# A change to a kernel

A Trainium2 kernel in Tile. Each change is traced through the code before it is run; then its result is given, and at the end why.

## The inputs

From the reference program:

~~~python
D_MODEL = 1024
BATCH = 1
SEQ = 1024
DEPTH = 1
FFN_HIDDEN = 2816
FFN_RESIDUAL_WEIGHT = 0.5
MLA_HEADS = 8
MLA_NOPE_DIM = 64
MLA_ROPE_DIM = 32
MLA_V_DIM = 64
Q_LORA_RANK = 192
KV_LORA_RANK = 128
ROPE_THETA = 10000.0
MAX_POS_OFFSET = 1024
FOX_HEADS = 8
FOX_HEAD_DIM = 64
FOX_WIDTH = FOX_HEADS * FOX_HEAD_DIM
FOX_BF_MIN = 1.0
FOX_BF_MAX = 6.0
MLA_WIDTH = MLA_HEADS * MLA_V_DIM
Q_BLOCK = 128
RMS_EPS = 1e-6
IN_SPLIT_SIZES = (Q_LORA_RANK, KV_LORA_RANK, MLA_ROPE_DIM,
                  FOX_WIDTH, FOX_WIDTH, FOX_WIDTH, FOX_HEADS,
                  D_MODEL, D_MODEL)
IN_WIDTH = sum(IN_SPLIT_SIZES)
kernel_name = "hybrid_mla_fox_macaron_gated"
_drawn_inputs = setup_inputs
def setup_inputs(seed: int = 0) -> dict:
    key = jax.random.key(seed)
    ks = iter(jax.random.split(key, 40))
    f32 = jnp.float32
    def w(shape, fan_in):
        return jax.random.normal(next(ks), (DEPTH,) + shape, f32) * (fan_in ** -0.5)
    def gain(*shape):
        return 1.0 + 0.02 * jax.random.normal(next(ks), (DEPTH,) + shape, f32)
    x = jax.random.normal(next(ks), (BATCH, SEQ, D_MODEL), f32)
    offsets = jax.random.randint(next(ks), (BATCH, 1), 0, MAX_POS_OFFSET, dtype=jnp.int32)
    positions = (offsets + jnp.arange(SEQ, dtype=jnp.int32)[None, :]).astype(jnp.int32)
    return {
        "x": x,
        "positions": positions,
        "ffn1_norm": gain(D_MODEL),
        "ffn1_w_gate": w((D_MODEL, FFN_HIDDEN), D_MODEL),
        "ffn1_w_up": w((D_MODEL, FFN_HIDDEN), D_MODEL),
        "ffn1_w_down": w((FFN_HIDDEN, D_MODEL), FFN_HIDDEN),
        "mix_norm": gain(D_MODEL),
        "w_in": w((D_MODEL, IN_WIDTH), D_MODEL),
        "mla_q_lat_norm": gain(Q_LORA_RANK),
        "mla_w_qb": w((Q_LORA_RANK, MLA_HEADS * (MLA_NOPE_DIM + MLA_ROPE_DIM)), Q_LORA_RANK),
        "mla_kv_lat_norm": gain(KV_LORA_RANK),
        "mla_w_kvb": w((KV_LORA_RANK, MLA_HEADS * (MLA_NOPE_DIM + MLA_V_DIM)), KV_LORA_RANK),
        "mla_q_nope_gain": gain(MLA_NOPE_DIM),
        "mla_q_rope_gain": gain(MLA_ROPE_DIM),
        "mla_k_nope_gain": gain(MLA_NOPE_DIM),
        "mla_k_rope_gain": gain(MLA_ROPE_DIM),
        "fox_q_gain": gain(FOX_HEAD_DIM),
        "fox_k_gain": gain(FOX_HEAD_DIM),
        "fox_b_f": jax.random.uniform(next(ks), (DEPTH, FOX_HEADS), f32, FOX_BF_MIN, FOX_BF_MAX),
        "w_branch_mla": w((MLA_WIDTH, D_MODEL), MLA_WIDTH),
        "w_branch_fox": w((FOX_WIDTH, D_MODEL), FOX_WIDTH),
        "b_gate": 0.02 * jax.random.normal(next(ks), (DEPTH, 2, D_MODEL), f32),
        "w_o": w((D_MODEL, D_MODEL), D_MODEL),
        "ffn2_norm": gain(D_MODEL),
        "ffn2_w_gate": w((D_MODEL, FFN_HIDDEN), D_MODEL),
        "ffn2_w_up": w((D_MODEL, FFN_HIDDEN), D_MODEL),
        "ffn2_w_down": w((FFN_HIDDEN, D_MODEL), FFN_HIDDEN),
    }
def setup_inputs(seed=0):
    import zlib
    import numpy as np
    out = dict(_drawn_inputs(seed))
    spreads = {}
    factors = {'ffn1_norm': 6.41,
     'mix_norm': 8.0,
     'mla_q_lat_norm': 8.0,
     'mla_kv_lat_norm': 8.0,
     'mla_q_nope_gain': 8.0,
     'mla_q_rope_gain': 8.0,
     'mla_k_nope_gain': 8.0,
     'mla_k_rope_gain': 8.0,
     'fox_q_gain': 8.0,
     'fox_k_gain': 8.0,
     'b_gate': 35.22,
     'ffn2_norm': 7.414}
    for name, (base, spread) in spreads.items():
        noise = np.random.default_rng([zlib.crc32(name.encode()), seed]).standard_normal(out[name].shape)
        drawn = base * np.exp(spread * noise) if base else spread * noise
        out[name] = __import__('jax').numpy.asarray(drawn.astype(out[name].dtype))
    for name, factor in factors.items():
        out[name] = (out[name] * factor).astype(out[name].dtype)
    return out
~~~

## The kernel

This version passes the check below. Parts that the changes do not touch are left out, as marked.

~~~python
from contextlib import contextmanager
import numpy as np
import concourse.bass as bass
import concourse.tile as tile
from concourse import mybir
from concourse.masks import make_causal_mask, make_identity, make_upper_triangular
F32 = mybir.dt.float32
F32R = mybir.dt.float32r
BF16 = mybir.dt.bfloat16
F16 = mybir.dt.float16
I32 = mybir.dt.int32
AF = mybir.ActivationFunctionType
ALU = mybir.AluOpType
AX = mybir.AxisListType
P = 128
T = 1024
NT = T // P
D = 1024
KD = D // P
# ... lines 20 to 22 left out
HEADS = 8
HD = 64
RD = 32
RH = RD // 2
# ... lines 27 to 32 left out
HALF = 512
# ... lines 34 to 36 left out
C_FQ = QLAT + KVLAT + RD
C_FK = C_FQ + HEADS * HD
C_FV = C_FK + HEADS * HD
C_FL = C_FV + HEADS * HD
C_GM = C_FL + HEADS
C_GF = C_GM + D
class Parts:
    def __init__(self, tiles, per):
        self.tiles, self.per = tiles, per
    def at(self, k, s=slice(None)):
        return self.tiles[k // self.per][:, k % self.per, s]
    def rows(self, k, n, s=slice(None)):
        return self.tiles[k // self.per][:, k % self.per:k % self.per + n, s]
class Layer:
# ... lines 51 to 56 left out
        self.opn = 0
        self.blocks, self.product_of = {}, []
    def psa(self, name="psa"):
        return self.ps.tile([P, 1024], F32, tag="a", bufs=2, name=name)
    def psb(self, name="psb"):
        return self.ps.tile([P, 512], F32, tag="b", bufs=3, name=name)
    def psg(self, name="psg"):
        return self.ps.tile([P, 512], F32, tag="g", bufs=1, name=name)
# ... lines 65 to 67 left out
    def slot(self, tag, dt=F32, n=2048):
        bufs = {"u": 8, "v": 4, "act": 4, "wd": 4}[tag]
        return self.big.tile([P, n], dt, tag=tag, bufs=bufs, name="s_" + tag)
    def parts(self, tag, rows, per, dt=F32, n=2048):
        tags = [tag] * (rows // per) if isinstance(tag, str) else tag
        return Parts([self.slot(t, dt, n).rearrange("p (k n) -> p k n", k=per) for t in tags], per)
# ... lines 74 to 86 left out
    def rsqrt1(self, ss, inv_n, engine=None):
# ... lines 88 to 92 left out
        nc.scalar.activation(y, ss, AF.Abs_reciprocal_sqrt, bias=self.eps, scale=inv_n)
# ... lines 94 to 100 left out
        last = traced[-1] if n else None
# ... lines 102 to 115 left out
    def follow(self, name):
        self.tc.add_manual_dep(
            self.nc.cur_bb.bb.instructions[-1], name,
            mybir.DependencyInfo(mybir.DependencyClass.NoSync, mybir.DependencyReason.DATA),
            reason="follow",
        )
# ... lines 122 to 126 left out
    def split_sb(self, hi, lo, src, scale=None, after=()):
        if scale is None:
            self.nc.scalar.copy(hi, src)
            self.nc.vector.tensor_tensor(out=lo, in0=src, in1=hi, op=ALU.subtract)
        else:
            self.nc.scalar.activation(hi, src, AF.Copy, scale=scale)
            if after:
                self.follow(after[0])
            self.nc.vector.scalar_tensor_tensor(
                out=lo, in0=src, scalar=scale, in1=hi, op0=ALU.mult, op1=ALU.subtract
            )
            if after:
                self.follow(after[1])
    def pow2(self, m, k, cols, other=None, engine=None):
        v = (engine or self.nc.vector).tensor_scalar
        n = m.shape[1]
        e, s, inv = (cols[:, c * n:(c + 1) * n] for c in range(3))
        v(out=e, in0=m, scalar1=2.0 ** -100, scalar2=None, op0=ALU.max)
        ei = e.bitcast(I32)
        v(out=ei, in0=ei, scalar1=0x7F800000, scalar2=None, op0=ALU.bitwise_and)
        unit = 2.0 ** 23
        v(out=s.bitcast(I32), in0=ei, scalar1=-1.0, scalar2=(k + 254) * unit, op0=ALU.mult, op1=ALU.add)
        v(out=inv.bitcast(I32), in0=ei, scalar1=-k * unit, scalar2=None, op0=ALU.add)
        if other is not None:
            v(out=inv, in0=inv, scalar1=other, scalar2=None, op0=ALU.mult)
        return s, inv
    def latest(self, engine):
        return next(i.name for i in reversed(self.nc.cur_bb.bb.instructions) if i.engine == engine)
    def spread_max(self, stat, n, m, ps=None):
        each = ps is not None
        if not each:
            ps = self.psb("mx")
        last = self.latest(mybir.EngineType.PE)
        for k in range(n):
            self.nc.tensor.matmul(
                ps[:, k * P:(k + 1) * P], lhsT=stat[:, k:k + 1].broadcast_to([P, P]), rhs=self.ident,
                start=True, stop=True,
            )
            self.follow(last)
        ps = ps[:, :n * P]
        if each:
            ps = ps.rearrange("p (a n) -> p a n", a=n)
        self.nc.vector.tensor_reduce(out=m, in_=ps, op=ALU.max, axis=AX.X)
    def plain(self, loads, norm, engine=None):
        nc = self.nc
        st = self.sm.tile([P, 6], F32, tag="bst", bufs=2, name="bst")
        flat = lambda w: w.rearrange("p k n -> p (k n)")
        box = {}
        def sums():
            last = self.latest(mybir.EngineType.Activation)
            for k, w in enumerate(loads):
                nc.scalar.activation(
                    self.spare[:, :512].bitcast(BF16), flat(w), AF.Abs, accum_out=st[:, k:k + 1]
                )
                self.follow(last)
# ... lines 182 to 192 left out
                h, l = (self.ring.tile([P, 2, KD, P], F16, tag=t, bufs=2, name=t) for t in ("whi", "wlo"))
# ... lines 194 to 202 left out
        box.update(sums=sums, biggest=biggest, spread=spread, hi=hi, lo=lo)
# ... lines 204 to 208 left out
                tc.tile_pool(name="big", bufs=1) as self.big, \
                tc.tile_pool(name="ring", bufs=1) as self.ring, \
                tc.tile_pool(name="dram", bufs=1, space=bass.MemoryType.DRAM) as self.dram, \
                tc.tile_pool(name="ps", bufs=1, space=bass.MemoryType.PSUM) as self.ps:
            self.layer()
    def layer(self):
        src = self.i["x"][0]
        x = self.parts("v", NT, 2)
        tags = dict(t1="wd", t2="v", t3="wd", t4="v", w="act", e=("u", "u", "u"), spare="wd", pre="wd")
        norm = self.norm_begin(x, None, ("u", "u"), raw="v", sums=tags)
        self.load_x(x, src, range(1))
        head = self.slot("wd")
        row, small = head[0:1, :D + 16], head[:, D:D + KD]
        self.nc.sync.dma_start(row[:, :D], self.i["ffn1_norm"][0:1, :])
        self.nc.sync.dma_start(small, self.i["ffn1_norm"][0].rearrange("(p k) -> p k", k=KD))
        self.load_x(x, src, range(1, 4))
# ... lines 225 to 232 stand in the diff
            if t < 0:
                mix["g"] = self.gain("mix_norm")
                mix["s"] = self.mix_s
                self.scale_gain(mix)
                lat["w"] = self.in_weights("lat", None)
                return
            parts = self.norm_parts(mix, t)
            parts[0]()
            held.append(parts[1:])
            if t >= 1:
                for f in held.pop(0):
                    f()
            if t == 5:
                lat["mark"] = [self.latest(e) for e in (mybir.EngineType.Activation, mybir.EngineType.DVE)]
# ... lines 247 to 253 stand in the diff
        self.constants2()
        for parts in held:
            for f in parts:
                f()
        for t in range(NT - 2, NT):
            self.lat_tile(lat["w"], mix, t)
# ... lines 260 to 266 stand in the diff
        self.load_x(x, self.xd, range(NT))
        ws.append(self.wo_weights(1, "v"))
        tags = dict(t1="v", t2="u", t3="v", t4="u", w="u", e=("wd", "wd", "act"), spare="v", pre="v")
        norm2 = self.norm_begin(x, self.gain("ffn2_norm"), ("act", "wd"), spill=self.xd2, raw="u", sums=tags)
        self.gain_scale(norm2)
        self.scale_gain(norm2)
        p0, p1 = (self.plain([l[0] for l in self.ffn_loads("ffn2", j)], norm2) for j in range(2))
# ... lines 274 to 284 left out
        banks = self.first_half(norm2, p0)
        self.spare = self.slot(tags["spare"])
        pending = self.ffn_up(norm2, "ffn2", p0, p1, banks, tags, {}, True)
# ... lines 288 to 297 left out
        steps = lambda t: self.norm_steps(norm, t, nc.gpsimd if t else None)
# ... lines 299 to 306 left out
            rows = norm["rows"] = [self.psb("gb") for _ in range(2)]
# ... lines 308 to 368 left out
        both = lambda t: [n[t][c]() for c in "qs"]
# ... lines 370 to 390 left out
    def constants(self):
        nc = self.nc
        c = self.cst
# ... lines 394 to 400 stand in the diff
        d = self.dram
        self.xd = d.tile([T, D], F32, name="xd")
        self.xd2 = d.tile([T, D], F32, name="xd2")
        self.actd = [d.tile([2, P, T], F32, name=f"actd{k}") for k in range(2)]
# ... lines 405 to 408 left out
        self.gd = d.tile([2, KD, P, T], F32, name="gd")
# ... lines 410 to 416 left out
    def constants2(self):
# ... lines 418 to 435 left out
        self.bg = c.tile([P, 2, KD], F32, name="bg")
# ... lines 437 to 440 left out
    def load_x(self, x, src, tiles, after=None):
        for t in tiles:
            self.nc.sync.dma_start(x.at(t), src[t * P:(t + 1) * P, :])
            if after is not None:
                self.follow(after)
    def gain(self, name):
# ... lines 447 to 455 stand in the diff
        self.nc.vector.tensor_reduce(
            out=cols[:, col:col + 1], in_=small, op=ALU.max, axis=AX.X, apply_absolute_value=True
        )
        return cols
    def gain_scale(self, st, cols=None):
# ... lines 461 to 474 left out
    def norm_parts(self, st, t):
        f = self.norm_steps(st, t)
        def scale():
            f["q"]()
# ... lines 479 to 486 stand in the diff
        hi, lo = st["hi"], st["lo"]
        if t % 4 == 0:
            for l in (hi, lo):
                per, n = (4, 2048) if st["dt"] is F32R else (8, 4096)
                l.append(self.parts(st["tags"][t // 4], KD, per, st["dt"], n))
# ... lines 492 to 496 left out
        box = {}
        rows = lambda a, k: a[:, k:k + 4, :]
        def square():
            if st["spill"] is not None:
                nc.sync.dma_start(st["spill"][t * P:(t + 1) * P, :], xt)
            ss = self.sm.tile([P, 1], F32, tag="ss", bufs=4, name="ss")
# ... lines 503 to 507 left out
        def scale():
            if "y" not in box:
                box["y"] = self.ring.tile([P, D], F32, tag="y", bufs=2, name="y")
            for k, g in enumerate(st.get("rows", (st["g"],))):
                c = slice(k * 512, k * 512 + g.shape[1])
                nc.vector.scalar_tensor_tensor(
                    out=box["y"][:, c], in0=xt[:, c], scalar=box["r"], in1=g, op0=ALU.mult, op1=ALU.mult
                )
        def transpose():
            ps = box["ps"] = self.psa().rearrange("p (k n) -> p k n", k=KD)
# ... lines 518 to 523 stand in the diff
                if not late:
                    nc.scalar.copy(o, a)
                else:
                    nc.scalar.activation(o, a, AF.Copy, scale=st["s"])
        def raw():
# ... lines 529 to 538 stand in the diff
                if not late:
                    nc.vector.tensor_tensor(out=o, in0=a, in1=b, op=ALU.subtract)
                else:
                    nc.vector.scalar_tensor_tensor(
                        out=o, in0=a, scalar=st["s"], in1=b, op0=ALU.mult, op1=ALU.subtract
                    )
        return dict(q=square, s=scale, t=transpose, h=high, r=raw, l=low)
    def col_load(self, pieces):
        nc = self.nc
        st = self.ring.tile([P, 8, P], F32, tag="stg", bufs=2, name="stg")
        k0 = 0
        for src in pieces:
# ... lines 551 to 554 left out
    def col_split(self, loaded, low=None, scale=None):
        st, k0 = loaded
        dt = F32R if scale is None else F16
        hi = self.ring.tile([P, 8, P], dt, tag="whi", bufs=2, name="whi")
        lo = self.ring.tile([P, 8, P], dt, tag="wlo", bufs=2, name="wlo")
# ... lines 560 to 565 left out
        (low or nc.vector).tensor_tensor(out=lo[:, :k0], in0=st[:, :k0], in1=hi[:, :k0], op=ALU.subtract)
# ... lines 567 to 576 left out
        ps = self.psa()
# ... lines 578 to 590 left out
        total, high, low, every = self.token_sums(norm)
# ... lines 592 to 596 left out
        stats, scales = {}, {}
        def out(n, pg, pu):
            s = slice(n * HALF, (n + 1) * HALF)
            a = self.ring.tile([P, HALF], F32, tag="y" if n == 0 else "atp", bufs=2, name="a0")
            nc.scalar.activation(a, pg, AF.Silu, scale=p0["inv"])
            nc.vector.scalar_tensor_tensor(out=a, in0=pu, scalar=p0["inv"], in1=a, op0=ALU.mult, op1=ALU.mult)
            nc.sync.dma_start(dst[0][:, s], a)
# ... lines 604 to 646 left out
            nc.vector.scalar_tensor_tensor(out=a, in0=p3, scalar=p1["inv"], in1=a, op0=ALU.mult, op1=ALU.mult)
# ... lines 648 to 654 left out
    def up_tiles(self, norm, name, tags, loads, stats, scales, sumd):
        box = {}
        self.injobs = self.in_jobs()
        def tile(j, ops, tok, finish, mid):
# ... lines 659 to 678 left out
            def extra():
# ... lines 680 to 682 left out
                if name == "ffn1":
                    load, n, values = self.injobs
                    if 0 < k <= n + 1:
                        last = self.latest(mybir.EngineType.DVE)
                        col = 1663 + k if k <= n else 1701
                        self.nc.vector.tensor_reduce(
                            out=self.spare[:, col:col + 1], in_=box.pop("in"), op=ALU.max, axis=AX.X,
                            apply_absolute_value=True,
                        )
                        self.follow(last)
                    if 0 <= k <= n:
                        box["in"] = load(k, self.slot("u")) if k < n else values(self.slot("u"))
                    if k == 4:
                        self.nc.sync.dma_start(
                            self.spare[:, 1692:1700], self.i["mix_norm"][0].rearrange("(p k) -> p k", k=KD)
                        )
# ... lines 699 to 707 stand in the diff
                if 0 <= k < KT:
                    box["down"] = self.down_load(name, k, self.slot(tags["pre"]))
                if k == KT:
                    self.down = [self.down_scale(0, self.psb("mx"))]
# ... lines 712 to 729 left out
    def act_sums(self, a, b, dst, last=False):
        sums = (
            (a[:, 2], a[:, 0], a[:, 1], ALU.subtract), (a[:, 3], a[:, 1], b[:, 1], ALU.add),
            (b[:, 2], a[:, 3], a[:, 0], ALU.subtract), (b[:, 3], b[:, 0], b[:, 2], ALU.subtract),
        )
        behind = [self.latest(e) for e in (mybir.EngineType.Pool, mybir.EngineType.SP)] if last else None
# ... lines 736 to 743 left out
    def token_sums(self, norm):
        v = self.nc.vector.tensor_tensor
        hi, lo = norm["hi"], norm["lo"]
        quarter = lambda k, n: (hi[n].rows(4 * k, 4), lo[n].rows(4 * k, 4))
        b11, b21 = (quarter(k, 0) for k in range(2))
        b12, b22 = norm["raw"].tiles
        new, src = {}, {}
        half = lambda e: slice(None) if e is None else slice(e * 256, (e + 1) * 256)
        def dest(k):
            if k not in new:
                both = self.parts(norm["sums"][f"t{k}"], 2 * KD // 2, 8, F16, 4096)
                new[k] = [both.rows(0, 4), both.rows(4, 4)]
            return new[k]
        def high(k, e=None):
            s = half(e)
            self.nc.scalar.copy(dest(k)[0][:, :, s], src[k, e])
        def low(k, e=None):
            s = half(e)
            v(out=dest(k)[1][:, :, s], in0=src[k, e], in1=dest(k)[0][:, :, s], op=ALU.subtract)
        def total(k, e=None):
            s = half(e)
            if k == 3:
                t = src[k, e] = self.ring.tile([P, 4, 256], F32, tag="atp", bufs=2, name="t3")
                v(out=t, in0=b22[:, :, s], in1=b12[:, :, s], op=ALU.subtract)
            elif k == 1:
                t = src[k, e] = b12[:, :, s]
# ... lines 770 to 781 stand in the diff
    def pair_load(self, name, j, tag):
        w = self.slot(tag).rearrange("p (a k n) -> p a k n", a=2, k=KD)
        for a, which in enumerate(("gate", "up")):
# ... lines 785 to 787 left out
    def pair_stat(self, w):
# ... lines 789 to 794 left out
        last = self.latest(mybir.EngineType.Activation)
# ... lines 796 to 798 left out
    def l1(self, src, col):
        n = src.shape[1]
        last = self.latest(mybir.EngineType.Activation)
# ... lines 802 to 812 left out
        first = 1568 + (32 if which else 0) + k
# ... lines 814 to 818 left out
        def load(k, slot):
            n = sum(e - b for b, e in cuts[k])
            st = slot[:, :KD * n].rearrange("p (k n) -> p k n", k=KD)
            at = 0
            for b, e in cuts[k]:
                self.nc.sync.dma_start(st[:, :, at:at + e - b], w[:, :, b:e])
                at += e - b
            return slot[:, :KD * n]
# ... lines 827 to 831 left out
    def in_scales(self, part):
        v = self.nc.vector
        raw, m = self.spare[:, 1664:1680], self.spare[:, 1680:1692]
        small, all3 = self.spare[:, 1692:1700], self.spare[:, 1700:1703]
        t, wkv, gkv = (all3[:, k:k + 1] for k in range(3))
        if part == 3:
            last = self.latest(mybir.EngineType.DVE)
# ... lines 839 to 842 left out
        ps = self.psb("mx")
# ... lines 844 to 851 left out
        self.spread_max(all3, 3, all3, ps)
        v.tensor_tensor(out=wkv, in0=wkv, in1=gkv, op=ALU.mult)
        s, inv = self.pow2(m, 14, self.ws[:, :36])
        ts, ti = self.pow2(t, 7, self.ws[:, 36:39])
        v.tensor_scalar(out=inv, in0=inv, scalar1=ti, scalar2=None, op0=ALU.mult)
# ... lines 857 to 862 stand in the diff
        v.tensor_scalar(out=i2, in0=self.win[3][1], scalar1=2.0 ** 18, scalar2=None, op0=ALU.mult)
        self.vscale = one, (s2, i2)
    def down_scale(self, c, ps):
        v = self.nc.vector
        cols = self.spare[:, 1632 + 16 * c:1648 + 16 * c]
# ... lines 868 to 871 left out
        s, inv = self.pow2(m, 13, cols)
        v.tensor_scalar(
            out=cols[:, 10:11], in0=inv[:, :1], scalar1=inv[:, 1:], scalar2=0.5, op0=ALU.mult, op1=ALU.mult
        )
        return s[:, :1], s[:, 1:], cols[:, 10:11]
    def pair_sums(self, w, stat, norm, scales, j):
# ... lines 878 to 903 stand in the diff
        n = 4
        for k in range(n):
            for i, (a, b) in enumerate(((wh, th), (wh, tl), (wl, th))):
                mm(
                    out, lhsT=a[:, k, :], rhs=b[:, k, :], start=start and k == 0 and i == 0,
                    stop=k == n - 1 and i == 2, skip_group_check=True,
                )
    def hidden_tile(self, ops, tok, e, nxt, finish, then, inv, late, mid, extra, col):
# ... lines 912 to 915 left out
        def step(k, bank, start):
            self.product(bank, ops[k], tok(k), start)
# ... lines 918 to 962 left out
    def ffn_down(self, x, old, name, tags, tail, pending):
        nc = self.nc
        wd = self.i[f"{name}_w_down"][0]
        sums, src = self.sumd[name == "ffn2"], self.actd[name == "ffn2"]
        CK = KT // 2
        order = (
            (0, "b11", 0, 0), (4, "b21", 0, 0), (6, "t2", 0, 1), (3, "t1", 1, 1),
            (2, "t3", 1, 1), (7, "b22", 0, 1), (5, "t4", 1, 0),
        )
        raw, staged = {k: b for (f, k), b in self.blocks.items() if f == name}, {}
# ... lines 973 to 985 left out
        steps = [(c, i, k) for c in range(2) for i in range(7) for k in range(CK)]
        def operand(src, scale, after=None):
# ... lines 988 to 1014 left out
        mx = self.psa("mx")
# ... lines 1016 to 1057 left out
            warm = self.sm.tile([P, 1], F32, tag="ss", bufs=4, name="warm")
# ... lines 1059 to 1077 left out
        inv = (10000.0 ** (-np.arange(RH) / RH)).astype(np.float32)
# ... lines 1079 to 1108 left out
        nc.scalar.activation(cos, r, AF.Sin, bias=self.halfpi, scale=-1.0)
# ... lines 1110 to 1113 left out
        c1, s2, c2, s1 = (
            tab.rearrange("p (t f) -> p t f", t=NT)[:, t, :].unsqueeze(1).broadcast_to([P, nh, RH]) for tab in tabs
        )
# ... lines 1117 to 1125 left out
        w_in = self.i["w_in"][0].rearrange("(k p) n -> p k n", p=P)
        n = sum(e - b for b, e in cuts)
        room = [self.slot(tag)[:, :4 * n].rearrange("p (k n) -> p k n", k=4) for _ in range(2)]
        for k, st in zip((0, 4), room):
# ... lines 1130 to 1134 left out
    def in_weights(self, name, c0, after=(), room=None):
        nc = self.nc
        w_in = self.i["w_in"][0].rearrange("(k p) n -> p k n", p=P)
# ... lines 1138 to 1140 left out
        scale = self.win[("lat", "q", "k", "v").index(name)][0]
# ... lines 1142 to 1155 left out
    def in_tile(self, ps, w, hT, t, ks=range(KD)):
# ... lines 1157 to 1164 left out
        ps = self.psbg()[:, :LATW]
        self.in_tile(ps, w, (norm["hi"], norm["lo"]), t)
        la = self.ring.tile([P, LATW], F32, tag="y", bufs=2, name="lat")
        self.nc.scalar.activation(la, ps, AF.Copy, scale=self.win[0][1])
# ... lines 1169 to 1172 left out
        due = {}
# ... lines 1174 to 1228 left out
        src = ps.rearrange("p (h d) -> p h d", h=HEADS)
# ... lines 1230 to 1249 left out
                sp[:, s, :].bitcast(F32).rearrange("p (g n) -> p g n", g=4),
            )
    def forget(self):
# ... lines 1253 to 1259 stand in the diff
        nc.sync.dma_start(z3, self.latd[:, :, C_FQ:].rearrange("t p h -> p t h"))
        fb = self.sm.tile([P, HEADS], F32, tag="fb", bufs=1, name="fb")
        nc.sync.dma_start(fb, self.i["fox_b_f"].partition_broadcast(P)[:, 0, :])
        last = self.latest(mybir.EngineType.DVE)
        v.tensor_tensor(out=z3, in0=z3, in1=fb.unsqueeze(1).broadcast_to([P, NT, HEADS]), op=ALU.add)
# ... lines 1265 to 1277 left out
        lf, pre = w[:, 6, :], w[:, 7, :]
# ... lines 1279 to 1360 left out
    def mla_proj(self, t):
# ... lines 1362 to 1409 left out
        W = HEADS * HD
# ... lines 1411 to 1469 left out
                        src[:, W:n].rearrange("d (g n) -> d g n", g=2),
                    )
# ... lines 1472 to 1479 stand in the diff
                return
            s, d, n = order[i]
            if i > 0 and order[i - 1][:2] == (s, d):
                weights[i] = weights[i - 1]
            else:
                c0 = (C_GM, C_GF)[s] + d * P
                load = self.col_load([w_in[:, c0:c0 + P].rearrange("(k p) n -> p k n", p=P)])
                weights[i] = self.col_split(load, scale=self.win[4 + 4 * s + d // 2][0])
        def step(i, q):
            s, d, n = order[i]
            if q == 0:
                self.gps = self.psb("psgate") if i % 2 and i < 2 else self.psg("psgate")
                prep(i + 1)
            self.proj_half(self.gps, weights[i], hT, n, range(4 * q, 4 * q + 4))
            if q == 1:
                z = self.ring.tile([P, HALF], F32, tag="y", bufs=2, name="z")
                inv = self.win[4 + 4 * s + d // 2][1]
                nc.scalar.activation(z, self.gps, AF.Tanh, bias=self.bg[:, s, d:d + 1], scale=inv)
# ... lines 1498 to 1509 stand in the diff
            for k in range(4):
                nc.sync.dma_start(self.mf.tiles[k], self.gd[0, 2 * k:2 * k + 2].rearrange("d p n -> p d n"))
        def prep(d):
            if d < KD:
                state[d] = self.branch_blocks(0, d)
        def step(d, n, last=False):
            if n == 0 and d % 2 == 0:
                prep(d + 2)
            ps = self.branch_half(box["at"], state[d - d % 2], d, n, self.psbg() if last else self.psg())
            z = self.mf.at(d, slice(n * HALF, (n + 1) * HALF))
# ... lines 1520 to 1529 stand in the diff
        GR = NT // 2
        def load(k):
            if k >= 2 * HEADS:
# ... lines 1533 to 1539 stand in the diff
            ops[k] = self.mla_ops(h) if a == 0 else self.fox_ops(h)
        load(0)
        pieces, prep, sig, mla = self.branch_mla_steps()
        done = 0
# ... lines 1544 to 1554 stand in the diff
            k, g = divmod(i, GR)
            a, h = divmod(k, HEADS)
            j = h % 2
            if g == 0:
                load(k + 1)
                if j == 0:
                    atp = self.ring.tile([P, T], F32, tag="atp", bufs=2, name="atp")
# ... lines 1562 to 1564 left out
            half = len(chunks) // 2 if len(chunks) > 2 else len(chunks)
# ... lines 1566 to 1568 left out
            for f in chunks[half:]:
                f()
            pr.append(self.scores(ops[k], 2 * g + 1, j, rs, pbuf))
            if i <= 55:
# ... lines 1573 to 1579 stand in the diff
                    pieces.pop(0)()
                if i == 55 + 1:
                    prep()
# ... lines 1583 to 1665 left out
        def product():
            po = self.psb("pspv")
            for kt in range(2 * g + 1):
                c, e = kt // 2, 1 - kt % 2
                for s in range(2):
                    mm(
                        po[:, :256], lhsT=v[:, kt, :], rhs=slab[:, s, c, e * 256:(e + 1) * 256],
                        start=kt == 0 and s == 0, stop=False,
                    )
            mm(po[:, 256:], lhsT=v[:, 2 * g + 1, :], rhs=slab[:, :, g, P:2 * P], start=False, stop=True)
            tmp = self.sm.tile([P, 4 * P], F32, tag="cmb", bufs=2, name="cmb")[rows]
            nc.scalar.copy(tmp, po[other])
            nc.vector.tensor_tensor(out=tmp, in0=po[rows], in1=tmp, op=ALU.add)
            at = atp[rows, g * 256:(g + 1) * 256]
            nc.gpsimd.tensor_copy(at[:, :P], tmp[:, :P])
            nc.gpsimd.tensor_tensor(out=tmp[:, P:2 * P], in0=tmp[:, P:2 * P], in1=tmp[:, 2 * P:3 * P], op=ALU.add)
            nc.gpsimd.tensor_tensor(out=at[:, P:], in0=tmp[:, P:2 * P], in1=tmp[:, 3 * P:], op=ALU.add)
            if g == NT // 2 - 1 and j == 1:
                self.finish_pair(a, h // 2, atp, rs)
# ... lines 1685 to 1733 left out
    def at_slots(self, tag):
        return [self.parts(tag, 4, 4, F16, 4096) for _ in range(2)]
    def split_at(self, at, a, p):
        if (a, p) == (1, 3):
            st = self.at_last
        else:
            st = self.ring.tile([P, T], F32, tag="stg", bufs=2, name="sta")
            self.nc.sync.dma_start(st, self.atd[a, p])
        self.split_sb(at[0].at(p), at[1].at(p), st)
    def branch_blocks(self, a, d):
# ... lines 1744 to 1787 stand in the diff
        for k in range(4):
            kk = (d % 2) * 4 + k
# ... lines 1790 to 1795 left out
    def branch_fox(self, first, hook):
        nc = self.nc
        first, at = first
# ... lines 1799 to 1860 left out
~~~

## The check

Each version is built for the chip and then run in the instruction-level simulator with its race detector on. The run must end, and the outputs must be finite and agree with the reference within bounds. A version can fail by a data race, a semaphore race, a deadlock, NaN or inf, wrong values, a read of memory that it has not written, or a refusal by the build. The simulator fills memory that was never written with NaN and refuses most reads of bytes that still belong to an earlier tile. Tile gives a tile its slot at its first write; tiles of one tag take their slots in the order in which the code first writes them, while other ready work may be reordered; a deadlock over slots is found when the kernel is built. The race detector takes semaphore waits and drains, with what follows from them, as order. Queue order serves between TensorE's matmuls and transposes, except in the row-tile case below; on another engine it does not order a compute instruction's write after an earlier compute instruction's read, whatever the distance. It also counts as data races, when nothing orders them, two engines on one PSUM bank and 32-partition quadrant, reads included; two matmuls from different row tiles of one tiling mode into one bank and quadrant; and two Pool instructions in which different Q7 cores both read or both write the same 16 partitions, the cores being counted from each operand's start partition. A wait on an engine's compute instruction covers its earlier compute instructions. Most reads of SBUF or PSUM bytes last written under another tensor's name are refused, padding included.

## Change 1, to the kernel above

~~~diff
--- before.py
+++ after.py
@@ -225,8 +225,10 @@
         loads = self.ffn_loads("ffn1", 0)
         self.load_x(x, src, range(4, NT))
         self.constants()
-        first = self.start(norm, loads, small, row, tags)
-        mix = self.norm_begin(None, None, ("u", "u"), spill=self.xd, half=True)
+        first, tags1 = self.start(norm, loads, small, row, tags), tags
+        tags = dict(t1="u", t2="v", t3="u", t4="v")
+        mix = self.norm_begin(None, None, ("u", "u"), spill=self.xd, raw="u", sums=tags)
+        mix["adder"] = self.nc.gpsimd
         lat = {}
         held = []
         def tail(t):
@@ -247,7 +249,7 @@
             if t >= 2:
                 self.lat_tile(lat["w"], mix, t - 2)
         p0, p1, banks, loads = first
-        pending = self.ffn_up(norm, "ffn1", p0, p1, banks, tags, loads, False)
+        pending = self.ffn_up(norm, "ffn1", p0, p1, banks, tags1, loads, False)
         x = self.parts("u", NT, 2)
         mix["x"] = x
         self.ffn_down(x, src, "ffn1", dict(raw=("act",) * 4 + ("u",) * 4 + ("act",) * 2, extra="v", acts="wd", both=("v", "v")), tail, pending)
@@ -260,7 +262,7 @@
         hT = mix["hi"], mix["lo"]
         gates = []
         self.in_proj(hT, gates, lat["mark"])
-        first = self.attention(gates)
+        first = self.attention(gates, mix)
         ws = []
         mixed = self.branch_fox(first, lambda: ws.append(self.wo_weights(0, "u")))
         x = self.parts("u", NT, 2)
@@ -394,7 +396,7 @@
         self.ident = c.tile([P, P], F32, name="ident")
         make_identity(nc, self.ident)
         self.eps = c.tile([P, 1], F32, name="eps")
-        self.ws = c.tile([P, 64], F32, name="ws")
+        self.ws = c.tile([P, 80], F32, name="ws")
         nc.gpsimd.memset(self.eps, EPS)
         warm = self.sm.tile([P, 1], F32, tag="ss", bufs=4, name="warm")
         nc.scalar.activation(warm, self.eps, AF.Abs_reciprocal_sqrt)
@@ -447,9 +449,9 @@
         g = self.ring.tile([P, D], F32, tag="atp", bufs=2, name="gain")
         self.nc.sync.dma_start(g, self.i[name].partition_broadcast(P)[:, 0, :])
         return g
-    def norm_begin(self, x, g, tags, spill=None, raw=None, sums=None, half=False):
+    def norm_begin(self, x, g, tags, spill=None, raw=None, sums=None):
         st = dict(x=x, g=g, tags=tags, spill=spill, hi=[], lo=[], raw=raw, sums=sums)
-        st["dt"], st["s"] = (F16 if half or raw is not None else F32R), None
+        st["dt"], st["s"] = (F16 if raw is not None else F32R), None
         return st
     def gain_max(self, small, col=2):
         cols = self.sm.tile([P, 4], F32, tag="tk", bufs=1, name="tk")
@@ -479,8 +481,8 @@
             f["s"]()
         def split():
             f["h"]()
+            f["l"]()
             f["r"]()
-            f["l"]()
         return scale, f["t"], split
     def norm_steps(self, st, t, engine=None):
         nc = self.nc
@@ -518,6 +520,7 @@
             for k in range(KD):
                 nc.tensor.transpose(ps[:, k, :], box["y"][:, k * P:(k + 1) * P], self.ident)
         late = t in st.get("late", ())
+        adder = engine or st.get("adder")
         def high():
             for k in (0, 4):
                 o, a = h.rows(k, 4, s), rows(box["ps"], k)
@@ -529,10 +532,10 @@
             if t >= 4 and st["raw"] is not None:
                 for k in (0, 4):
                     o = st["raw"].rows(k, 4, s)
-                    if engine is None:
+                    if adder is None:
                         nc.scalar.copy(o, rows(box["ps"], k))
                     else:
-                        engine.tensor_tensor(out=o, in0=h.rows(k, 4, s), in1=l.rows(k, 4, s), op=ALU.add)
+                        adder.tensor_tensor(out=o, in0=h.rows(k, 4, s), in1=l.rows(k, 4, s), op=ALU.add)
         def low():
             for k in (0, 4):
                 o, a, b = l.rows(k, 4, s), rows(box["ps"], k), h.rows(k, 4, s)
@@ -699,9 +702,20 @@
                         self.nc.sync.dma_start(
                             self.spare[:, 1703:1704], self.i["mla_kv_lat_norm"][0].rearrange("(p k) -> p k", k=1)
                         )
+                    if 12 < k <= 16:
+                        last = self.latest(mybir.EngineType.DVE)
+                        self.nc.vector.tensor_reduce(
+                            out=self.spare[:, 1691 + k:1692 + k], in_=box.pop("br"), op=ALU.max, axis=AX.X,
+                            apply_absolute_value=True,
+                        )
+                        self.follow(last)
+                    if 12 <= k < 16:
+                        box["br"] = self.branch_load(k - 12, self.slot(tags["pre"]))
                     for part, at in enumerate((9, 13, 17, 12, 18)):
                         if k == at:
                             self.in_scales(part)
+                    if k == 18:
+                        self.branch_scales()
                 k = j - 4
                 if 0 < k <= KT:
                     self.l1(box.pop("down").rearrange("p k d n -> p (k d n)"), self.down_cols(1, k - 1))
@@ -770,12 +784,12 @@
                 for p in b11:
                     v(out=t, in0=t, in1=p[:, :, s], op=ALU.subtract)
             elif k == 2:
-                t = src[k, e] = b22
-                v(out=t, in0=t, in1=b12, op=ALU.subtract)
+                t = src[k, e] = b22[:, :, s]
+                v(out=t, in0=t, in1=b12[:, :, s], op=ALU.subtract)
             else:
-                t = src[k, e] = b22
-                v(out=t, in0=b21[0], in1=t, op=ALU.subtract)
-                v(out=t, in0=t, in1=b21[1], op=ALU.add)
+                t = src[k, e] = b22[:, :, s]
+                v(out=t, in0=b21[0][:, :, s], in1=t, op=ALU.subtract)
+                v(out=t, in0=t, in1=b21[1][:, :, s], op=ALU.add)
         def every(k):
             return quarter(k // 4, k // 4) if k in (0, 4) else quarter(1, 0) if k == 1 else new[k - 1 - k // 4]
         return total, high, low, every
@@ -857,6 +871,10 @@
         v.tensor_scalar(out=inv[:, 4:], in0=inv[:, 4:], scalar1=0.5, scalar2=None, op0=ALU.mult)
         self.win = [(s[:, k:k + 1], inv[:, k:k + 1]) for k in range(12)]
         self.mix_s = ts
+        ss, si = self.ws[:, 64:72], self.ws[:, 72:80]
+        v.tensor_scalar(out=ss, in0=s[:, 4:], scalar1=0.25, scalar2=None, op0=ALU.mult)
+        v.tensor_scalar(out=si, in0=inv[:, 4:], scalar1=4.0, scalar2=None, op0=ALU.mult)
+        self.wsum = [(ss[:, k:k + 1], si[:, k:k + 1]) for k in range(8)]
         one = self.pow2(wkv, 7, self.ws[:, 39:42])
         s2, i2 = self.ws[:, 42:43], self.ws[:, 43:44]
         v.tensor_scalar(out=s2, in0=self.win[3][0], scalar1=ts, scalar2=2.0 ** -18, op0=ALU.mult, op1=ALU.mult)
@@ -878,26 +896,27 @@
         nc = self.nc
         self.spread_max(stat, 1, stat[:, 1:2])
         scale, scales[j] = self.pow2(stat[:, 1:2], 14, stat[:, 2:5], norm["inv"])
-        pool = nc.gpsimd.tensor_tensor
+        yield from self.operands(w, scale, ("stg", "whi", "wlo", "atp"), "11 12 - 21 s2 12 s3 22")
+    def operands(self, w, scale, tags, order):
+        pool = self.nc.gpsimd.tensor_tensor
         (a11, a12), (a21, a22) = ([w[:, a, k:k + 4, :] for k in (0, 4)] for a in range(2))
         s = self.ring.tile([P, 2, 4, P], F32, tag="y", bufs=2, name="sums")
         s3, s2 = s[:, 0], s[:, 1]
         pool(out=s3, in0=a11, in1=a21, op=ALU.subtract)
         pool(out=a21, in0=a21, in1=a22, op=ALU.add)
         pool(out=s2, in0=a21, in1=a11, op=ALU.subtract)
-        def split(src):
-            tag = ("stg", "whi", "wlo", "atp")[self.opn % 4]
+        src = {"11": a11, "12": a12, "21": a21, "22": a22, "s2": s2, "s3": s3}
+        yield None
+        for name in order.split():
+            if name == "-":
+                pool(out=a12, in0=a12, in1=s2, op=ALU.subtract)
+                self.behind = self.latest(mybir.EngineType.Pool)
+                continue
+            tag = tags[self.opn % len(tags)]
             self.opn += 1
             o = self.ring.tile([P, 2, 4, P], F16, tag=tag, bufs=2, name="op")
-            self.split_sb(o[:, 0], o[:, 1], src, scale)
-            return o[:, 0], o[:, 1]
-        yield None
-        yield split(a11)
-        yield split(a12)
-        pool(out=a12, in0=a12, in1=s2, op=ALU.subtract)
-        self.behind = self.latest(mybir.EngineType.Pool)
-        for src in (a21, s2, a12, s3, a22):
-            yield split(src)
+            self.split_sb(o[:, 0], o[:, 1], src[name], scale)
+            yield o[:, 0], o[:, 1]
     def product(self, out, op, tok, start):
         mm = self.nc.tensor.matmul
         (wh, wl), (th, tl) = op, tok
@@ -1253,7 +1272,7 @@
         nc = self.nc
         v = nc.vector
         N = NT * HEADS
-        room, parts = self.slot("u"), self.slot("u", F32R)
+        room, parts = self.slot("act"), self.slot("v", F32R)
         w = room[:, :8 * N].rearrange("p (k n) -> p k n", k=8)
         z, az, e, u, l, m = (w[:, i, :] for i in range(6))
         z3 = z.rearrange("p (t h) -> p t h", t=NT)
@@ -1472,8 +1491,7 @@
     def gate_steps(self, hT):
         nc = self.nc
         w_in = self.i["w_in"][0]
-        order = [(s, d, n) for s in range(2) for d in range(KD) for n in range(2)]
-        order = order[:24] + [(1, d, n) for n in range(2) for d in range(4, KD)]
+        order = [(0, d, n) for d in range(4) for n in range(2)]
         weights = {}
         def prep(i):
             if i >= len(order):
@@ -1498,12 +1516,67 @@
                 nc.sync.dma_start(self.gd[s, d][:, n * HALF:(n + 1) * HALF], z)
         prep(0)
         return [lambda a=(i, q): step(*a) for i in range(len(order)) for q in range(2)]
+    def gate_pairs(self, every):
+        nc = self.nc
+        w_in = self.i["w_in"][0]
+        pairs = [(0, 4), (0, 6), (1, 0), (1, 2), (1, 4), (1, 6)]
+        box = {"ops": []}
+        def begin(p):
+            if p >= len(pairs):
+                return
+            s, d = pairs[p]
+            w = box["w"] = self.slot("act").rearrange("p (a k n) -> p a k n", a=2, k=KD)
+            for a in range(2):
+                c0 = (C_GM, C_GF)[s] + (d + a) * P
+                nc.sync.dma_start(w[:, a], w_in[:, c0:c0 + P].rearrange("(k p) n -> p k n", p=P))
+        def sums(p):
+            if p >= len(pairs):
+                return
+            s, d = pairs[p]
+            box["gen"] = self.operands(
+                box.pop("w"), self.wsum[4 * s + d // 2][0], ("stg", "whi", "wlo"), "12 11 - s2 s3 22 21 12"
+            )
+            next(box["gen"])
+            box["ops"] += [next(box["gen"]) for _ in range(2)]
+        def step(p, q):
+            s, d = pairs[p]
+            inv = self.wsum[4 * s + d // 2][1]
+            if q == 0:
+                box["e"] = self.slot("u").rearrange("p (d n m) -> p d n m", d=2, n=2)
+            e = box["e"]
+            first = q in (0, 1, 5)
+            if first:
+                box["ps"] = self.psg("psgate")
+            ps = box["ps"]
+            self.product(ps, box["ops"].pop(0), every((1, 0, 3, 5, 6, 2, 4)[q]), first)
+            if q < 5:
+                box["ops"].append(next(box["gen"]))
+            def out(a, n, src=None):
+                z = e[:, a, n]
+                if src is None:
+                    nc.vector.tensor_tensor(out=z, in0=ps, in1=z, op=ALU.add)
+                nc.scalar.activation(
+                    z, z if src is None else src, AF.Tanh, bias=self.bg[:, s, d + a:d + a + 1], scale=inv
+                )
+            if q in (0, 2, 3):
+                nc.scalar.copy(e[:, q // 3, (q + 1) // 2 % 2 if q < 3 else 1], ps)
+            elif q == 4:
+                out(1, 0, ps)
+            else:
+                out(*{1: (0, 0), 5: (1, 1), 6: (0, 1)}[q])
+            if q == 4:
+                begin(p + 1)
+            if q == 6:
+                for a in range(2):
+                    nc.sync.dma_start(self.gd[s, d + a], e[:, a].rearrange("p n m -> p (n m)"))
+                sums(p + 1)
+        return begin, sums, [lambda a=(p, q): step(*a) for p in range(len(pairs)) for q in range(7)]
     def branch_mla_steps(self):
         nc = self.nc
         box, state = {}, {}
         def piece(p):
             if p == 0:
-                box["at"] = self.at_slots("u")
+                box["at"] = [self.parts(tag, 4, 4, F16, 4096) for tag in ("u", "act")]
             self.split_at(box["at"], 0, p)
         def gates():
             self.mf = self.parts("u", KD, 2)
@@ -1520,10 +1593,11 @@
             nc.vector.scalar_tensor_tensor(out=z, in0=z, scalar=1.0, in1=ps, op0=ALU.add, op1=ALU.mult)
         pieces = [lambda p=p: piece(p) for p in range(4)]
         return pieces, lambda: prep(0), gates, [lambda last=False, a=(d, n): step(*a, last) for d in range(KD) for n in range(2)]
-    def attention(self, gates):
+    def attention(self, gates, mix):
         nc = self.nc
         vbuf = {}
         pbuf = self.parts("act", 4, 2)
+        values = self.slot("act", F16, 4096).rearrange("p (b t c) -> p b t c", b=2, t=NT)
         self.pcount = 0
         self.rest = None
         ops = {}
@@ -1533,7 +1607,7 @@
                 return
             a, h = divmod(k, HEADS)
             if h % 2 == 0:
-                vb = vbuf[k // 2] = self.slot("act", F16, 4096)[:, :2 * T].rearrange("p (t c) -> p t c", t=NT)
+                vb = vbuf[k // 2] = values[:, k // 2 % 2]
                 nc.sync.dma_start(
                     vb, self.vd[a][:, :, h * P:(h + 2) * P].rearrange("t p c -> p t c")
                 )
@@ -1544,11 +1618,20 @@
         late = None
         for _ in range(5):
             gates.pop(0)()
+        sum_of, high, low, every = self.token_sums(mix)
+        begin, sums, steps = self.gate_pairs(every)
+        gates += steps
         total = len(gates)
-        jobs = self.branch_jobs()
         chain = self.forget()
-        for i in (2, 6, 8, 10):
-            jobs.setdefault(i, []).append(lambda: next(chain, None))
+        jobs = {}
+        at = lambda i, f: jobs.setdefault(i, []).append(f)
+        for i in (0, 3, 5, 6):
+            at(i, lambda: next(chain, None))
+        for n, (k, e) in enumerate((k, e) for k in (3, 1, 2, 4) for e in range(2)):
+            for f in (sum_of, high, low):
+                at(n + 1, lambda f=f, k=k, e=e: f(k, e))
+        at(8, lambda: begin(0))
+        at(10, lambda: sums(0))
         for i in range(2 * HEADS * GR):
             for f in jobs.get(i, ()):
                 f()
@@ -1573,7 +1656,7 @@
                 while gates and done < total * (i + 1) / 55:
                     gates.pop(0)()
                     done += 1
-                if len(gates) <= 8 and pieces:
+                if len(gates) <= 3 and pieces:
                     pieces.pop(0)()
             else:
                 while pieces:
@@ -1744,44 +1827,28 @@
         w = self.i[("w_branch_mla", "w_branch_fox")[a]][0]
         load = self.col_load([w[:, e * P:(e + 1) * P].rearrange("(k p) n -> p k n", p=P) for e in (d, d + 1)])
         return self.col_split(load, scale=self.bs[a])
-    def branch_jobs(self):
-        nc = self.nc
-        st = self.ws[:, 44:54]
-        box = {}
-        def load(k):
-            w = self.i[("w_branch_mla", "w_branch_fox")[k // 2]][0].rearrange("(k p) n -> p k n", p=P)
-            box[k] = self.slot("u")
-            nc.sync.dma_start(box[k].rearrange("p (k n) -> p k n", k=2), w[:, k % 2 * 2:k % 2 * 2 + 2, :])
-        def largest(k, e):
-            last = self.latest(mybir.EngineType.DVE)
-            nc.vector.tensor_reduce(
-                out=st[:, 2 * k + e:2 * k + e + 1], in_=box[k][:, e * T:(e + 1) * T], op=ALU.max, axis=AX.X,
-                apply_absolute_value=True,
-            )
-            self.follow(last)
-        def scales():
-            v = nc.vector
-            m = st[:, 8:10]
-            v.tensor_reduce(out=m, in_=st[:, :8].rearrange("p (a b) -> p a b", a=2), op=ALU.max, axis=AX.X)
-            self.spread_max(m, 2, m, self.psb("mx"))
-            t, _ = self.pow2(m, 14, self.ws[:, 54:60])
-            (s1, i1), (s2, i2) = self.vscale
-            both = self.ws[:, 60:61]
-            v.tensor_scalar(out=both, in0=t[:, :1], scalar1=s1, scalar2=2.0 ** 60, op0=ALU.mult, op1=ALU.min)
-            v.scalar_tensor_tensor(out=both, in0=t[:, 1:], scalar=s2, in1=both, op0=ALU.mult, op1=ALU.min)
-            self.bs = self.ws[:, 61:62], self.ws[:, 62:63]
-            for o, i in zip(self.bs, (i1, i2)):
-                v.tensor_scalar(out=o, in0=both, scalar1=i, scalar2=None, op0=ALU.mult)
-            self.bi = self.ws[:, 63:64]
-            v.reciprocal(self.bi, both)
-            v.tensor_scalar(out=self.bi, in0=self.bi, scalar1=0.5, scalar2=None, op0=ALU.mult)
-        due = {}
-        for k in range(4):
-            due.setdefault(6 * k + 8, []).append(lambda k=k: load(k))
-            for e in range(2):
-                due.setdefault(6 * k + 14 + 3 * e, []).append(lambda k=k, e=e: largest(k, e))
-        due[38] = [scales]
-        return due
+    def branch_load(self, k, slot):
+        w = self.i[("w_branch_mla", "w_branch_fox")[k // 2]][0].rearrange("(k p) n -> p k n", p=P)
+        self.nc.sync.dma_start(slot.rearrange("p (k n) -> p k n", k=2), w[:, k % 2 * 2:k % 2 * 2 + 2, :])
+        return slot
+    def branch_scales(self):
+        v = self.nc.vector
+        m = self.spare[:, 1708:1710]
+        v.tensor_reduce(
+            out=m, in_=self.spare[:, 1704:1708].rearrange("p (a b) -> p a b", a=2), op=ALU.max, axis=AX.X
+        )
+        self.spread_max(m, 2, m, self.psb("mx"))
+        t, _ = self.pow2(m, 14, self.ws[:, 54:60])
+        (s1, i1), (s2, i2) = self.vscale
+        both = self.ws[:, 60:61]
+        v.tensor_scalar(out=both, in0=t[:, :1], scalar1=s1, scalar2=2.0 ** 60, op0=ALU.mult, op1=ALU.min)
+        v.scalar_tensor_tensor(out=both, in0=t[:, 1:], scalar=s2, in1=both, op0=ALU.mult, op1=ALU.min)
+        self.bs = self.ws[:, 61:62], self.ws[:, 62:63]
+        for o, i in zip(self.bs, (i1, i2)):
+            v.tensor_scalar(out=o, in0=both, scalar1=i, scalar2=None, op0=ALU.mult)
+        self.bi = self.ws[:, 63:64]
+        v.reciprocal(self.bi, both)
+        v.tensor_scalar(out=self.bi, in0=self.bi, scalar1=0.5, scalar2=None, op0=ALU.mult)
     def branch_half(self, at, wb, d, n, ps):
         (ah, al), (wh, wl) = at, wb
         t = slice(n * HALF, (n + 1) * HALF)
~~~

### Trace

1. The hunks in order.
- `layer`: `mix` gets `raw="u"`, `sums` tags t1/t3 "u" and t2/t4 "v", and a Pool `adder`. `ffn_up` keeps `tags1`, and `attention` receives `mix`.
- `ws` grows from 64 to 80 columns.
- `norm_begin` loses `half`; the dtype is still F16 for `mix`.
- `split` now runs h, l, r, and `raw` uses `adder`.
- `extra` loads the branch weights at k=12..15 into `tags["pre"]`, reduces them into `spare[:, 1704:1708]`, and calls `branch_scales` at k=18.
- `total` slices by half for k=2 and k=4.
- `wsum` occupies `ws[:, 64:80]`.
- `pair_sums` is split into `operands`.
- `forget` moves its slots from "u","u" to "act","v".
- `gate_steps` shrinks to 8 entries.
- `gate_pairs` is new: slots "act" and "u", ring tags stg/whi/wlo/y, PSUM tag "g".
- `box["at"]` uses "u" and "act".
- `attention` gets one `values` tile in "act", token-sum jobs at i=1..8, `begin(0)` at 8, `sums(0)` at 10, and a pieces threshold of 3.
- `branch_jobs` is replaced by `branch_load` and `branch_scales`.

2. Does `raw` read `l` before it is written? `split` now calls `f["l"]()` before `f["r"]()`, so the Pool add sees both parts. Its operands `h`, `l` and `o` lie in SBUF, which is legal for Pool.

3. Do the new `spare` columns collide? `1691 + k` for k=13..16 gives 1704..1707, and `m` is 1708:1710. The printed users stop at 1703. `down_cols` starts from `1568 + (32 if which else 0) + k`, and `down_scale` reaches 1664. `branch_scales` reads `self.vscale`, which `in_scales` sets in its last part; part 4 runs at k=18, in the loop just above the call. `box.pop("br")` at k takes the load of k-1. Every column has a writer before its read.

4. Does the slot count of tag "u" (8 slots) hold in the tail of `ffn_down`? `x` takes 4. Each `self.parts(tags, KD, 8, F16, 4096)` is one tile, so hi and lo for two halves take 4 more. `raw` adds two F32 tiles of 4×512 from t=4. That is 10 tiles over the tail, but `x` tiles retire as they are normed. At t=4's split, x tiles 0 and 1 are done, giving 2+2+2+2 = 8 if `raw` is allocated there. The allocation lines (492 to 496) and the use of `raw=("u",)*4` in `ffn_down` are left out, so this cannot be closed fully.

5. Does "u" hold in `attention`? At entry it holds hi0, lo0, hi1, lo1, b12, b22, which is 6. T3 (i=1,2) makes 7 and T1 (i=3,4) makes 8. b12 is last read by `total(2, 1)` at i=6 and b22 by `low(4, 1)` at i=8. `every` uses `quarter(0,0)`, `quarter(1,0)` and `quarter(1,1)`, so `hi[1]` and `lo[1]` stay live. From i=9, six tiles are live, and `e` fits. The allocations in `mla_ops` and `fox_ops` are left out.

6. Does "act" (4 slots) hold? `pbuf` takes 2 and `values` takes 1, leaving one slot for `room`, then `w`, then `at[1]`. The chain is advanced at i = 0, 3, 5, 6, four calls as before, ahead of `begin(0)` at i=8. `begin(p+1)` comes at q=4. The splits of pair p are issued two in `sums` and five at q=0..4, and the q=4 `next` stands before `begin`. So all readers of `w` precede the next load. `begin(6)` returns early.

7. When does the first pair step run? The gate list starts with 16 steps; five are popped, leaving 11, and 42 are added, so `total` = 53. The loop condition is `done < 53*(i+1)/55`.
- i=0: the bound is 0.96, so `done` becomes 1.
- i=9: the bound is 9.64, so `done` becomes 10.
- i=10: the bound is 10.6, so `done` becomes 11.
- i=11: the bound is 11.56, and the 12th pop is `step(0, 0)`.

`sums(0)` ran at i=10, so `box["ops"]` holds two entries. At i=54 the bound is 53 and all gates are done. The old steps, which use whi/wlo and `psg`, finish at i=10 if lines 1544 to 1554 pop nothing more.

8. Ring slots for operands. The tags rotate over stg, whi, wlo with 2 slots each, and at most three operands are live. At i=10, `sums(0)` allocates "y" `sums`, and then the last old step allocates `z` in "y": two tiles in two slots. That step holds one whi/wlo pair for d=3, and the second slots are free. No cycle shows here.

9. The arithmetic of the seven products. The order yields A12, A11, S2, S3, A22, S1 (`a21` after the add) and S4 (`a12 - s2`). The `every` indices are 1, 0, 3, 5, 6, 2, 4, giving B21, B11, `new[2]`, `new[3]` (5-1-1), `new[4]` (6-1-1), `new[1]` and B22. With T1 = B12-B11, T2 = B22-T1, T3 = B22-B12 and T4 = B21-T2:
- q0: `ps` = A12·B21 = P2, copied to `e[0,0]`.
- q1: a fresh `ps` = P1; `out(0,0)` gives P1+P2 = C11 and leaves `ps` unchanged.
- q2: `ps` = P1+S2·T2 = U2; the index is (3//2)%2 = 1, so it goes to `e[0,1]`.
- q3: `ps` = U2+S3·T3 = U3, copied to `e[1,1]`.
- q4: `ps` = U3+A22·(B21-T2) = C21, through `out(1,0,ps)`.
- q5: a fresh `ps` = S1·T1 = P5; `e[1,1]` = U3+P5 = C22.
- q6: `ps` = P5+S4·B22; `e[0,1]` = U2+P5+P3 = C12.

All four blocks are right. The sum jobs run in the order 3, 1, 2, 4: T3 reads b12 before T1 overwrites it, T2 reads b12 as T1, and T4 reads b22 as T2. The halves are disjoint columns.

10. PSUM. All steps use the single "g" bank through one tile per group, so Tile orders PE writes against ACT and DVE reads. The Trainium skill, "PSUM — Partial Sum Buffer", allows a synchronised read in mid-group. A VectorE instruction may take one PSUM input, and `out` uses one. `product` passes `skip_group_check=True`, so continuing after `stop` is accepted.

11. Range. The weight scale of 0.25 leaves room for S4, a sum of four blocks, and `si` multiplies by 4 to undo it. Token sums use exponent 7 and stay far below the F16 maximum. Pairs have even d, so both blocks share `wsum[4*s + d//2]`.

12. The tail. `len(gates) <= 3` first holds at `done` = 50, at i=51 (bound 50.1), during pair 5. `at[0]` takes "u" with 6 token tiles and at most two `e` tiles; the earlier `e` has been stored, so it fits. `at[1]` takes "act". At that point steps q0..q3 of pair 5 have run, and the q4 split of `w` is issued later, at i=52. The write `lo` into `at[1]` is a DVE instruction that needs the slot `w` holds. The q4 split reads `w` on ACT and DVE and depends on neither `at` tile, so the scheduler may run it first. Program order between them is not forced by a tag: the piece uses "stg" and the last operand may too. The count of `self.opn` decides the tag. The staging tile `sta` of piece 0 is released only after `lo`. Piece 1 comes after q4 at i=52, so "stg" holds `sta` plus at most one operand at a time when the operand of three splits earlier has been consumed. That operand (split at q1, used at q3) is free. No cycle forms.

13. Weighing. No certain fault was found. The riskiest place is the single spare "act" slot, passed from `w` to `at[1]`; it closes because the q4 split needs only one free ring slot, which q3's product releases. The "u" count in the tail and the "v" count rest on unprinted lines, so a slot deadlock is the main remaining risk. The forecast is a pass.

Verdict before the run: it passes the check (chance of passing: 62 in 100).

### Result

The version deadlocked.

~~~text
DeadlockException: Deadlock detected!
Tile s_v_14626 (needed by I-14627, InstDMACopy from kernel.py::822) is waiting for a slot of tag 'v' of pool 'big' (bufs=4); all of that tag's slots are held by s_v_13852, s_v_13896, s_v_13923, s_v_14485.
Tile a0_14004 (needed by I-14005, InstActivation from kernel.py::604) is waiting for a slot of tag 'atp' of pool 'ring' (bufs=2); all of that tag's slots are held by op_14001, t3_13926.
Tile pst_14084 (needed by I-14087, InstMatmult from kernel.py::926) is waiting for a slot of tag 'a' of pool 'ps' (bufs=2); all of that tag's slots are held by psa_13933, psa_14013.
If the tiles on a line above must be live at the same time, raise bufs= for their tag or give some of them another tag.
  line 1924, in kernel: with tile.TileContext(nc) as tc:
~~~

## Trying a fix

`a0_14004` is the Silu output of `out`, tag "atp" for n=1. Its two slots are held by `t3_13926` and `op_14001`. `product` waits for `pst_14084`, whose "a" banks are held by `psa_13933` and `psa_14013`, one likely awaiting that Silu. `s_v_14626` is a load into "v"; only ffn2 has `pre="v"`, so the hang is there. `pair_sums` picks its ring from `self.opn % 4`. `operands` now also counts `gate_pairs`: 6 pairs × 7 = 42, 42 % 4 = 2, so ffn2's rotation moves by two tags and puts an early operand on "atp". If its old phase was 0, the second operand moves from "whi" to "atp". A repair can leave ffn2 the old phase; subtracting 42 when the gate pairs end also keeps attention's rotation.

~~~diff
--- before.py
+++ after.py
@@ -1532,4 +1532,5 @@
         def sums(p):
             if p >= len(pairs):
+                self.opn -= 7 * len(pairs)
                 return
             s, d = pairs[p]
~~~

`sums(6)` is called once, at q=6 of pair 5, after all 42 operands have been issued, so `self.opn` returns to the value it would have without gate pairs. The early ffn2 operands then take the tags of the passing version, and `a0` should find its "atp" slot. No tile or slot is added. What remains is a fault hidden behind the deadlock: a race or a refused read in attention, or wrong values from the new products. Chance of passing: 77 in 100.

The patched version passed the check.

The run confirms that putting `self.opn` back by 42 removes the deadlock; the patched version was not run on a chip. It does not show the order of waits. "so the hang is there" takes the load of `s_v_14626` to be the one with `tags["pre"]`, a guess at left-out lines. The run does place the fault after the gate pairs, because the patch changes only tags that are chosen after them. The patch cures the fault and gives up no overlap or part of the change. The counter stays shared, so a further caller of `operands` would need the same care.

## Why change 1 failed

The rule comes from the code and the message: "atp" has `bufs=2`, and a tile needs a free slot at its first write. With both held, the Silu cannot start, and what waits for its bank likely keeps an operand live. The message does not say what keeps `t3_13926` live.

Before the change only `pair_sums` advanced the counter, among the printed lines, and the phase that it left suited `t3` and `a0`. Among the printed lines that phase was the only protection: none of them tied an operand's tag to what else used the ring. The wait for "v" is likely a consequence.

On a chip. The build stops while the instructions are being ordered, so no program exists and nothing reaches a chip.

The trace in hindsight. No step visited ffn2 after the refactor. Step 1 recorded only "`pair_sums` is split into `operands`", and step 8 counted ring slots inside `attention` alone. Step 12 came close with "The count of `self.opn` decides the tag", but applied it to pair 5 only.

The printed code showed a counter on `self`, a second caller, a modulus of 4, and `t3` and `a0` in "atp". That marks a shifted phase as a slot risk, although the exact collision lies in unprinted lines.

Step 12 is also off by one. At i=50 the bound is 49.15, so `done` reaches 50 there, and q4 runs at i=51.

The "u", "v" and "act" uses that step 13 called risky stand unchanged in the patched version, so they were not the fault.

To carry over. When a helper that picks pool tags from a shared counter gains a new caller, count the added increments modulo the rotation length. Then recount the live tiles of each tag for every later caller.
